# A change to a kernel

A Trainium2 kernel in Tile. Each change is traced through the code before it is run; then its result is given, and at the end why.

## The inputs

From the reference program:

~~~python
D_MODEL = 1024
BATCH = 1
SEQ = 1024
DEPTH = 1
CTX_LEN = 256
GRID_W = 64
EPS = 1e-6
N_MOD = 6
A_WIDTH = D_MODEL
A_GROUPS = 8
A_GROUP_DIM = A_WIDTH // A_GROUPS
A_CHUNK = 128
B_HEADS = 4
B_DK = D_MODEL // 2 // B_HEADS
B_DV = D_MODEL // B_HEADS
B_QK_WIDTH = B_HEADS * B_DK
B_V_WIDTH = B_HEADS * B_DV
GATE_RANK = 16
GATE_TEMP = 16.0
GLA_CHUNK = 64
D_FF = ((8 * D_MODEL // 3 + 255) // 256) * 256
IN_SIZES = (A_WIDTH, A_WIDTH, B_QK_WIDTH, B_QK_WIDTH, B_V_WIDTH, B_V_WIDTH,
            GATE_RANK, GATE_RANK, D_MODEL, D_MODEL)
kernel_name = "hybrid_gmlp_gla_diffusion_block"
_first_inputs = setup_inputs
_narrow_inputs = setup_inputs
~~~

The reference program's inputs, by name, type and shape:

~~~text
x: float32 [1, 1024, 1024]
c: float32 [1, 1024]
ctx: float32 [1, 256, 1024]
c_ctx: float32 [1024]
w_ada: float32 [1, 1024, 6144]
b_ada: float32 [1, 6144]
norm1_g: float32 [1, 1024]
w_in: float32 [1, 1024, 7200]
ln_v_g: float32 [1, 1024]
ln_v_b: float32 [1, 1024]
w_spatial: float32 [1, 8, 128, 128]
b_spatial: float32 [1, 8, 128]
w_alpha_f: float32 [1, 16, 512]
b_alpha_f: float32 [1, 512]
w_alpha_b: float32 [1, 16, 512]
b_alpha_b: float32 [1, 512]
gla_norm_g: float32 [1, 1024]
w_branch_a: float32 [1, 1024, 1024]
w_branch_b: float32 [1, 1024, 1024]
w_out: float32 [1, 1024, 1024]
norm2_g: float32 [1, 1024]
w_ffn_in: float32 [1, 1024, 5632]
w_ffn_out: float32 [1, 2816, 1024]
final_norm_g: float32 [1024]
~~~

## The kernel

This version passes the check below. Parts that the changes do not touch are left out, as marked.

~~~python
import itertools
from contextlib import ExitStack
import concourse.bass as bass
import concourse.tile as tile
from concourse import mybir
from concourse.masks import make_identity
from concourse._compat import with_exitstack
F32 = mybir.dt.float32
F32R = mybir.dt.float32r
U32 = mybir.dt.uint32
AF = mybir.ActivationFunctionType
ALU = mybir.AluOpType
AX = mybir.AxisListType
PSUM = bass.MemoryType.PSUM
P = 128
T = 1024
TC = 256
D = 1024
KT = D // P
NT = T // P
NTC = TC // P
HEADS = 4
DV = 256
EPS = 1e-6
C_U, C_V, C_Q, C_K, C_VV, C_R, C_AF, C_GA, C_GB = 0, 1024, 2048, 2560, 3072, 4096, 5120, 5152, 6176
DFF = 2816
NF = DFF // P
# ... lines 28 to 56 left out
):
# ... lines 58 to 62 left out
    cst = ctx.enter_context(tc.tile_pool(name="cst", bufs=1))
    slots = ctx.enter_context(tc.tile_pool(name="slots", bufs=40))
    wraw = ctx.enter_context(tc.tile_pool(name="wraw", bufs=3))
    wspl = ctx.enter_context(tc.tile_pool(name="wspl", bufs=4))
    scope = ctx.enter_context(ExitStack())
    small = scope.enter_context(tc.tile_pool(name="small", bufs=2))
    def next_small(name):
        nonlocal small
        scope.close()
        small = scope.enter_context(tc.tile_pool(name=name, bufs=2, reuse_waits="tile"))
    dram = ctx.enter_context(tc.tile_pool(name="dram", bufs=1, space=bass.MemoryType.DRAM))
    psm = ctx.enter_context(tc.tile_pool(name="psm", bufs=4, space=PSUM))
    psg = ctx.enter_context(tc.tile_pool(name="psg", bufs=4, space=PSUM))
    uid = [0]
    def nm(s):
        uid[0] += 1
        return f"{s}_{uid[0]}"
    def slot(shape, dt=F32):
        return slots.tile(shape, dt, tag="s", name=nm("s"))
    def bank(shape=(P, 512)):
        return psm.tile(list(shape), F32, tag="m", name=nm("m"))
    def gbank(shape=(P, 512)):
        return psg.tile(list(shape), F32, tag="g", name=nm("g"))
    def f(ap):
        return ap.bitcast(F32)
    ident = cst.tile([P, P], F32, name="ident")
    make_identity(nc, ident)
    prow_c = cst.tile([16, P], F32, name="prow_c")
    nc.sync.dma_start(prow_c[0:8, :], c[0].rearrange("(k p) -> k p", p=P))
    nc.sync.dma_start(prow_c[8:16, :], c_ctx.rearrange("(k p) -> k p", p=P))
    prow = cst.tile([48, P], F32, name="prow")
# ... lines 94 to 101 left out
    sel = cst.tile([1, 4], F32, name="sel")
    nc.vector.memset(sel[:, 0:2], 1.0)
    nc.vector.memset(sel[:, 2:4], 0.0)
    ones = cst.tile([P, P], F32, name="ones")
    nc.vector.memset(ones, 1.0)
    nhalf = cst.tile([P, 8], F32, name="nhalf")
    nc.vector.memset(nhalf, -0.5)
    mtmp = slot([P, 2, P])
    mask_up = cst.tile([P, P], U32, name="mask_up")
    mask_lo = cst.tile([P, P], U32, name="mask_lo")
# ... lines 112 to 133 left out
    cs = cst.tile([P, KT, 2], F32, name="cs")
# ... lines 135 to 138 left out
    cs4 = cst.tile([P, KT, 4], F32R, name="cs4")
    nc.vector.tensor_copy(cs4[:, :, 0:2], cs)
    nc.vector.tensor_sub(cs4[:, :, 2:4], cs, f(cs4[:, :, 0:2]))
    pcol = cst.tile([P, 48], F32, name="pcol")
    n1c, n2c, lngc, lnbc, glac = (pcol[:, 8 * i:8 * i + 8] for i in range(5))
    bac = (pcol[:, 40:44], pcol[:, 44:48])
    def rstd_of(ss, n, width):
        r = small.tile([P, 8], F32, tag="rstd", name=nm("rstd"), bufs=6)
        nc.vector.tensor_scalar(r[:, :n], ss, 1.0 / width, EPS, op0=ALU.mult, op1=ALU.add)
        nc.gpsimd.tensor_tensor(r[:, :n], r[:, :n], nhalf[:, :n], op=ALU.pow)
        return r
    def rms_scaled(xt, dst=None):
        if dst is None:
            dst = slot([P, D])
        ss = small.tile([P, 1], F32, tag="ss", name=nm("ss"), bufs=4)
        nc.scalar.activation(dst, xt, AF.Square, accum_out=ss)
        r = rstd_of(ss, 1, D)
        nc.vector.tensor_scalar(dst, xt, r[:, 0:1], None, op0=ALU.mult)
        return dst
    def modulate_T(xn_tiles, ks, dst, scale, shift, flip):
        n = P * len(xn_tiles)
        pt = gbank()
        for i, k in enumerate(ks):
            for j, xt in enumerate(xn_tiles):
                nc.tensor.transpose(pt[:, i * n + j * P:i * n + (j + 1) * P], xt[:, k * P:(k + 1) * P], ident)
        for i, k in enumerate(ks):
            src, hi_ap, lo_ap = pt[:, i * n:(i + 1) * n], dst(0, k), dst(1, k)
            raw = small.tile([P, 512], F32, tag="raw", name=nm("raw"), bufs=4)
            nc.scalar.activation(hi_ap, src, AF.Identity, bias=shift(k), scale=scale(k))
            nc.vector.tensor_scalar(raw[:, :n], src, scale(k), shift(k), op0=ALU.mult, op1=ALU.add)
            (nc.gpsimd if flip(k) else nc.vector).tensor_sub(lo_ap, raw[:, :n], f(hi_ap))
    class Fm:
        def __init__(self, halves=2):
            self.t = [[[] for _ in range(KT // 2)] for _ in range(2)]
            for _ in range(halves):
                self.more()
        def more(self):
            for part in range(2):
                for k in range(KT // 2):
                    self.t[part][k].append(slot([P, 2, 512], F32R))
        def get(self, part, k, t0, n):
            h, o = divmod(t0, 512)
            return self.t[part][k // 2][h][:, k % 2, o:o + n]
    def normed(xs, fm_get, scale, shift):
        for t0 in range(0, len(xs), 4):
            grp = xs[t0:t0 + 4]
            w = P * len(grp)
            each = 512 // w
            for k in range(0, KT, each):
                modulate_T(grp, range(k, k + each), lambda part, k: fm_get(part, k, t0 * P, w), scale, shift, lambda k: k % 2 == 1)
    hc = [[slot([P, 4, TC], F32R) for _ in range(2)] for _ in range(2)]
    def hc_get(part, k, t0, n):
        return hc[part][k // 4][:, k % 4, t0:t0 + n]
    lo_sub = [None]
    def split_w(raw, shape, pool=None):
        if pool is None:
            hi = wspl.tile(shape, F32R, tag="w", name=nm("whi"))
            lo = wspl.tile(shape, F32R, tag="w", name=nm("wlo"))
        else:
            hi, lo = slot(shape, F32R), slot(shape, F32R)
        nc.scalar.copy(hi, raw)
        lo_sub[0] = nc.vector.tensor_sub(lo, raw, f(hi)).ins
        return hi, lo
    def raw_w(shape):
        return wraw.tile(shape, F32, tag="r", name=nm("wr"))
    first = [None]
    def load_in_order(dst, src):
        if first[0] is None:
            first[0] = nc.sync.dma_start(dst, src).ins
        else:
            with tc.issue_after(first[0]):
                first[0] = nc.sync.dma_start(dst, src).ins
    nload = [0]
    def load_w(dst, src):
        nload[0] += 1
        if nload[0] <= 3:
            load_in_order(dst, src)
        else:
            with tc.issue_after(first[0]):
                nc.sync.dma_start(dst, src)
    def load_fm(w, c0):
        raw = raw_w([P, KT, P])
        load_w(raw, w[:, c0:c0 + P].rearrange("(k p) f -> p k f", p=P))
        return split_w(raw, [P, KT, P])
    PASS = ((0, 0), (0, 1), (1, 0))
    def mm_fm(ps, ws, get, t0, n, nk=KT):
        for k in range(nk):
            for i, (a, b) in enumerate(PASS):
                nc.tensor.matmul(ps, ws[a][:, k, :], get(b, k, t0, n), start=k == 0 and i == 0, stop=k == nk - 1 and i == 2)
    def tm_unit(w, c0, get, nt, evac):
        banks = [bank((P, 2, 256)) for _ in range(nt // 2)]
        for kh in range(2):
# ... lines 231 to 233 left out
            for tp, ps in enumerate(banks):
# ... lines 235 to 241 left out
                if kh == 1:
                    evac(ps, tp)
    def fm_unit(w, c0, get, evac, halves=(0, 1), ws=None):
        ws = ws or load_fm(w, c0)
        for h in halves:
            ps = bank()
            mm_fm(ps, ws, get, h * 512, 512)
            evac(ps, h)
        return ws
    def rows_of(src, n):
        tiles = []
        for t in range(n):
            xt = slot([P, D])
            load_in_order(xt, src[t * P:(t + 1) * P, :])
            tiles.append(xt)
        return tiles
# ... lines 258 to 283 left out
    def aft_evac(dst, ps):
        nc.scalar.copy(dst, ps)
        for d in range(2):
            sl = slice(64 * d + 32, 64 * d + 64)
            nc.vector.tensor_sub(dst[sl], ps[sl], f(dst[sl]))
# ... lines 289 to 298 left out
    sh1 = cst.tile([P, 8, 2], F32, name="sh1")
    s1 = cst.tile([P, 8, 2], F32, name="s1")
# ... lines 301 to 307 left out
    msk = small.tile([P, 2, 2], F32, tag="msk", name="msk", bufs=1)
# ... lines 309 to 329 left out
        def evac(ps, tp, h=h):
            if h == 0:
                xl.extend(rows_of(x, NT))
                xl[:4] = [rms_scaled(t) for t in xl[:4]]
            for j in range(2):
                nc.scalar.copy(vc[j][:, h, :], ps[:, j, :])
# ... lines 336 to 341 left out
    def log_gates(d, pieces):
# ... lines 343 to 357 left out
        lt = small.tile([P, T // 64], F32, tag="lt", name=nm("lt"), bufs=4)
        nc.vector.tensor_copy(lt, e.rearrange("p (c t) -> p c t", t=64)[:, :, 63 if d == 0 else 0])
        return e, gt, lt
    def gates(d, pieces):
        e, gt, lt = log_gates(d, pieces)
        e4 = e.rearrange("p (s c t) -> p s c t", c=2, t=64)[:, :, d, :]
        l2 = lt.rearrange("p (s c) -> p s c", c=2)[:, :, d]
        nc.vector.tensor_sub(e4, e4, l2.unsqueeze(2).to_broadcast([P, NT, 64]))
        nc.scalar.activation(gt, e, AF.Exp, scale=1.0 / 16)
        nc.scalar.activation(e, e, AF.Exp, scale=-1.0 / 16)
        return lt, gt, e
    def kv_products(kmat, sls, vs):
        ptr = gbank()
        kt = small.tile([P, 2, P], F32, tag="kt", name=nm("kt"), bufs=2)
        for j, sl in enumerate(sls):
            nc.tensor.transpose(ptr[:, j * P:(j + 1) * P], kmat[:, sl], ident)
        nc.scalar.copy(kt[:, :len(sls), :], ptr[:, :P * len(sls)])
        pkv = gbank((P, 2, DV))
        for j, vt in enumerate(vs):
            nc.tensor.matmul(pkv[:, j, :], kt[:, j, :], vt, start=j == 0, stop=True, skip_group_check=True)
        return pkv
    def seq(n):
        return slice(n * P, (n + 1) * P)
# ... lines 381 to 385 left out
    def proj(name, n=8):
        return [dram.tile([P, T], F32, name=f"{name}{i}", tag=f"{name}{i}") for i in range(n)]
    bd = proj("bd")
    def head_gates(h):
        eqs, eks, dec = [], [], []
        for d in range(2):
            lt, eq, ek = gates(d, [(h, aft[:, o:o + 512], o) for o in (0, 512)])
            eqs.append(eq)
            eks.append(ek)
            dc = small.tile([P, NT], F32, tag="dec", name=nm("dec"), bufs=4)
            nc.vector.tensor_add(dc[:, :NT - 1], lt[:, 1:2 * NT - 2:2], lt[:, 2:2 * NT:2])
            nc.vector.tensor_copy(dc[:, NT - 1:NT], lt[:, 0:1] if d == 0 else lt[:, 2 * NT - 1:2 * NT])
            nc.scalar.activation(dc, dc, AF.Exp, scale=1.0 / 16)
            dec.append(dc)
        return eqs, eks, dec
    def head_products(h, eqs, eks):
        def times(es, scale):
            def evac(ps, hf):
                for e in es:
                    sl = e[:, hf * 512:(hf + 1) * 512]
                    nc.vector.scalar_tensor_tensor(sl, ps, scale, sl, op0=ALU.mult, op1=ALU.mult)
            return evac
        v = [slot([P, 4, DV]) for _ in range(2)]
        tm_unit(w_in, C_VV + h * DV, hT.get, NT, lambda ps, tp: nc.scalar.copy(v[tp // 2][:, 2 * (tp % 2):2 * (tp % 2) + 2, :], ps))
        fm_unit(w_in, C_K + h * P, hT.get, times(eks, 1.0))
        fm_unit(w_in, C_Q + h * P, hT.get, times(eqs, float(P) ** -0.5))
        return v
    def head(h, qq, kk, dec, v, between):
        def vt(n):
            return v[n // 4][:, n % 4, :]
        last = [None]
        def in_order(emit):
            if last[0] is None:
                last[0] = emit().ins
            else:
                with tc.issue_after(last[0]):
                    last[0] = emit().ins
        store = [[slot([P, 4, DV]) for _ in range(2)] for _ in range(2)]
        def mst(d, n):
            return store[d][n // 4][:, n % 4, :]
        for d in range(2):
            n = (NT - 1) * d
            nc.vector.tensor_scalar(mst(d, n), sctx[h // 2][:, h % 2, d, :], dec[d][:, NT - 1:NT], None, op0=ALU.mult)
        groups = []
        for g in ((0, 1), (2, 3), (4, 5), (6,)):
            groups += [(0, g), (1, tuple(NT - 1 - n for n in g))]
        def keys_T(d, ns):
            ptr = gbank()
            kt = small.tile([P, 2, P], F32, tag="kt", name=nm("kt"), bufs=2)
            def emit():
                for j, n in enumerate(ns):
                    r = nc.tensor.transpose(ptr[:, j * P:(j + 1) * P], kk[d][:, seq(n)], ident)
                return r
            in_order(emit)
            nc.scalar.copy(kt[:, :len(ns), :], ptr[:, :P * len(ns)])
            return kt
        def advance(d, ns, kt):
            pkv = gbank((P, 2, DV))
            def emit():
                for j, n in enumerate(ns):
                    r = nc.tensor.matmul(pkv[:, j, :], kt[:, j, :], vt(n), start=j == 0, stop=True, skip_group_check=True)
                return r
            in_order(emit)
            for j, n in enumerate(ns):
                n2 = n + 1 - 2 * d
                t = small.tile([P, DV], F32, tag="nst", name=nm("nst"), bufs=3)
                nc.vector.tensor_add(t, pkv[:, j, :], mst(d, n))
                nc.vector.tensor_scalar(mst(d, n2), t, dec[d][:, min(n, n2):min(n, n2) + 1], None, op0=ALU.mult)
# ... lines 454 to 461 left out
        def scores(hf):
            for d, mask in ((0, mask_up), (1, mask_lo)):
                pa = gbank((P, 4, P))
                def emit():
                    for j in range(4):
                        sl = seq(4 * hf + j)
                        r = nc.tensor.matmul(pa[:, j, :], kk[d][:, sl], qq[d][:, sl], start=j == 0, stop=True, skip_group_check=True)
                    return r
# ... lines 470 to 473 left out
            att = small.tile([P, 4, P], F32, tag="raw", name=nm("att"), bufs=4)
            nc.vector.tensor_add(att.rearrange("p s i -> p (s i)"), attz[0], attz[1])
            return att
        def outputs(jp, att):
            po = gbank((P, 2, DV))
            def emit():
                for j in range(2):
                    n = 2 * jp + j
                    nc.tensor.matmul(po[:, j, :], qq[1][:, seq(n)], mst(1, n), start=j == 0, stop=False, skip_group_check=True)
                    nc.tensor.matmul(po[:, j, :], qq[0][:, seq(n)], mst(0, n), start=False, stop=False, skip_group_check=True)
                for j in range(2):
                    n = 2 * jp + j
                    r = nc.tensor.matmul(po[:, j, :], att[:, n % 4, :], vt(n), start=False, stop=True, skip_group_check=True)
                return r
            in_order(emit)
            on = small.tile([P, 2, DV], F32, tag="raw", name=nm("on"), bufs=4)
            ss = small.tile([P, 2], F32, tag="ss2", name=nm("ss2"))
            for j in range(2):
                nc.scalar.activation(on[:, j, :], po[:, j, :], AF.Square, accum_out=ss[:, j:j + 1])
            r = rstd_of(ss, 2, DV)
            for j in range(2):
                nc.scalar.activation(on[:, j, :], po[:, j, :], AF.Copy, scale=r[:, j:j + 1])
            return on
        def outputs_T(jp, on):
            pt = gbank((P, 2, DV))
            def emit():
                for fo in range(2):
                    for j in range(2):
                        r = nc.tensor.transpose(pt[:, fo, j * P:(j + 1) * P], on[:, j, fo * P:(fo + 1) * P], ident)
                return r
            in_order(emit)
            for fo in range(2):
                nc.vector.tensor_scalar(rb[fo][:, 2 * jp * P:2 * (jp + 1) * P], pt[:, fo, :], glac[:, 2 * h + fo:2 * h + fo + 1], None, op0=ALU.mult)
        atts = [scores(0), scores(1)]
        ons = []
        for jp in range(5):
            if jp < 4:
                ons.append(outputs(jp, atts[jp // 2]))
            if jp >= 1:
                outputs_T(jp - 1, ons[jp - 1])
        for fo in range(2):
            nc.sync.dma_start(bd[2 * h + fo], rb[fo])
    ev_bufs, banks = 7, (bank, gbank)
    last_pe = [None]
    def pe(ins):
        if last_pe[0] is not None:
            tc.add_manual_dep(ins.ins, last_pe[0].name, mybir.DependencyInfo(mybir.DependencyClass.NoSync, mybir.DependencyReason.DATA), reason="pe")
        last_pe[0] = ins.ins
        return ins
    def parts_of(raw, shape=(P, 2, 512)):
        hi, lo = slot(list(shape), F32R), slot(list(shape), F32R)
        nc.scalar.copy(hi, raw)
        nc.vector.tensor_sub(lo, raw, f(hi))
        return hi, lo
    def combined(op, xs, ys, eng):
        out = []
        for i, (a, b) in enumerate(zip(xs, ys)):
            o = slot([P, 2, 512])
            getattr(eng[i], op)(o, a, b)
            out.append(o)
        return out
    def moving(tiles):
        return [parts_of(t) for t in tiles]
    def block_T(blk, xns, t, get_bank, scale, shift):
        for j in range(2):
            blk[j][t] = [slot([P, 2, 512]) for _ in range(2)]
        for k in range(KT):
            pt = get_bank()
            for i in range(4):
                pe(nc.tensor.transpose(pt[:, i * P:(i + 1) * P], xns[i][:, k * P:(k + 1) * P], ident))
            dst = blk[k // 4][t][(k % 4) // 2][:, k % 2, :]
            if k % 2:
                nc.vector.tensor_scalar(dst, pt, scale(k), shift(k), op0=ALU.mult, op1=ALU.add)
            else:
                nc.scalar.activation(dst, pt, AF.Identity, bias=shift(k), scale=scale(k))
    def first_operands(op, blk):
        op["B11"], op["B21"] = moving(blk[0][0]), moving(blk[1][0])
    def other_operands(op, blk, after):
        b11, b21, b12, b22 = blk[0][0], blk[1][0], blk[0][1], blk[1][1]
        dve = (nc.vector, nc.vector)
        t3 = combined("tensor_sub", b22, b12, dve)
        op["T3"] = moving(t3)
        t2 = combined("tensor_add", t3, b11, dve)
        op["T2"] = moving(t2)
        after()
        op["T1"] = moving(combined("tensor_sub", b12, b11, dve))
        op["T4"] = moving(combined("tensor_sub", b21, t2, dve))
        op["B22"] = moving(b22)
    def weights(w, cols):
        got = []
        for c0 in cols:
            t = raw_w([P, KT, P])
            nc.sync.dma_start(t, w[:, c0:c0 + P].rearrange("(k p) f -> p k f", p=P))
            got.append(t)
        return got
    def weights_a(va):
        hi, lo = split_w(va, [P, KT, P])
        return {"A11": (hi[:, 0:4, :], lo[:, 0:4, :]), "A12": (hi[:, 4:8, :], lo[:, 4:8, :])}
    def weights_s(va, ga, ops, eng):
        a11, a12, a21, a22 = va[:, 0:4, :], va[:, 4:8, :], ga[:, 0:4, :], ga[:, 4:8, :]
        s32, s14 = slot([P, 2, 4, P]), slot([P, 2, 4, P])
        nc.vector.tensor_sub(s32[:, 0], a11, a21)
        nc.vector.tensor_sub(s32[:, 1], a22, s32[:, 0])
        eng.tensor_add(s14[:, 0], s32[:, 1], a11)
        eng.tensor_sub(s14[:, 1], a12, s32[:, 1])
        for t, names in ((s32, ("S3", "S2")), (s14, ("S1", "S4"))):
            hi, lo = parts_of(t, (P, 2, 4, P))
            for i, name in enumerate(names):
                ops[name] = hi[:, i], lo[:, i]
        both = slot([P, 2, 4, P], F32R)
        nc.scalar.copy(both[:, 0], a22)
        nc.vector.tensor_sub(both[:, 1], a22, f(both[:, 0]))
        ops["A22"] = both[:, 0], both[:, 1]
    def product(ps, wts, mov, start):
        for k in range(4):
            for i, (a, b) in enumerate(PASS):
                pe(nc.tensor.matmul(ps, wts[a][:, k, :], mov[k // 2][b][:, k % 2, :], start=start and k == 0 and i == 0, stop=k == 3 and i == 2, skip_group_check=True))
    def tmp(s):
        return small.tile([P, 512], F32, tag="ev", name=nm(s), bufs=ev_bufs)
    def ahead_1(q, op, get_bank):
        q["A"] = get_bank()
        product(q["A"], q["ops"]["A11"], op["B11"], True)
        if q.get("p1") is None:
            q["p1"] = tmp("p1")
        nc.scalar.copy(q["p1"], q["A"])
    def ahead_2(q, op):
        product(q["A"], q["ops"]["A12"], op["B21"], False)
    def others(q, op, sink, mid=None):
        ops, p1 = q["ops"], q["p1"]
        X, Y, q7, u3 = banks[1](), banks[1](), tmp("q7"), tmp("u3")
        product(X, ops["S3"], op["T3"], True)
        nc.scalar.copy(q7, X)
        if mid:
            mid()
        sink(1, 1, q["A"])
        product(X, ops["S2"], op["T2"], False)
        nc.vector.tensor_add(u3, X, p1)
        nc.gpsimd.tensor_sub(q7, u3, q7)
        product(Y, ops["S1"], op["T1"], True)
        nc.vector.tensor_add(u3, Y, u3)
        sink(2, 2, u3)
        product(X, ops["A22"], op["T4"], False)
        nc.vector.tensor_add(p1, X, p1)
        sink(2, 1, p1)
        product(Y, ops["S4"], op["B22"], False)
        nc.vector.tensor_add(q7, Y, q7)
        sink(1, 2, q7)
    def early_quads(op, todo, at, get_bank, p1s=None, between=None):
        pair = [{"ops": weights_a(*weights(todo[at + i][0], todo[at + i][1][:1])), "p1": p1s[i] if p1s else None} for i in range(2)]
        for q in pair:
            ahead_1(q, op, get_bank)
        if between:
            between()
        for q in pair:
            ahead_2(q, op)
        return pair
    def run_quads(op, todo, quads, hook=None):
        for fi, (w, cols, sink) in enumerate(todo):
            if fi < len(quads):
                if fi:
                    weights_s(*weights(w, cols), quads[fi]["ops"], nc.vector)
                others(quads[fi], op, sink)
            else:
                va, ga = weights(w, cols)
                q = {"ops": weights_a(va)}
                weights_s(va, ga, q["ops"], nc.gpsimd)
                ahead_1(q, op, banks[0])
                others(q, op, sink, lambda: (ahead_2(q, op), hook and hook(fi)))
    def half(t):
        return slice((t - 1) * 512, t * 512)
    def four():
        t = [slot([P, 2, 512]) for _ in range(2)]
        return [t[i // 2][:, i % 2, :] for i in range(4)]
    def wide(w, c0, op, sink, hook):
        sums = [slot([P, 2, 512]) for _ in range(2)]
        def load(i, j, kp):
            t = raw_w([P, 2, 512])
            k0 = (4 * j + 2 * kp) * P
            nc.sync.dma_start(t, w[k0:k0 + 2 * P, c0 + i * 512:c0 + (i + 1) * 512].rearrange("(k p) f -> p k f", p=P))
            return t
        def operand(name, kp):
            s = sums[kp]
            if name in ("A11", "A12", "A22"):
                t = load(int(name[1]) - 1, int(name[2]) - 1, kp)
            elif name == "S3":
                t, r = load(0, 0, kp), load(1, 0, kp)
                nc.vector.tensor_sub(s, t, r)
                t = s
            elif name == "S2":
                t = load(1, 1, kp)
                nc.vector.tensor_sub(s, t, s)
# ... lines 665 to 672 left out
        def product4(banks, name, mov, start, side=()):
            side = list(side)
            for kp in range(2):
                wts = operand(name, kp)
                for tt in range(4):
                    for kk in range(2):
                        for i, (a, b) in enumerate(PASS):
                            pe(nc.tensor.matmul(banks[tt], op[mov][kp][b][:, kk, tt * P:(tt + 1) * P], wts[a][:, kk, :], start=start and kp == 0 and kk == 0 and i == 0, stop=kp == 1 and kk == 1 and i == 2, skip_group_check=True))
                if kp == 0:
                    for s in side:
                        s()
            hook(name)
        def each(fn):
            return [lambda tt=tt: fn(tt) for tt in range(4)]
        A, X = [gbank() for _ in range(4)], [bank() for _ in range(4)]
# ... lines 688 to 694 left out
        Y = [gbank() for _ in range(4)]
        def u(tt):
            nc.vector.tensor_add(u3[tt], X[tt], p1[tt])
            nc.vector.tensor_sub(q7[tt], u3[tt], q7[tt])
        product4(Y, "S1", "T1", True, each(u))
        def c22(tt):
            nc.vector.tensor_add(u3[tt], Y[tt], u3[tt])
            sink(2, 2, tt, u3[tt])
        product4(X, "A22", "T4", False, each(c22))
        def c21(tt):
            nc.vector.tensor_add(p1[tt], X[tt], p1[tt])
            sink(2, 1, tt, p1[tt])
        product4(Y, "S4", "B22", False, each(c21))
        for tt in range(4):
            nc.vector.tensor_add(q7[tt], Y[tt], q7[tt])
            sink(1, 2, tt, q7[tt])
    def h_moving(j, t):
        return [(hT.t[0][2 * j + kp][t], hT.t[1][2 * j + kp][t]) for kp in range(2)]
    def h_raw(j, t):
        out = []
        for hi, lo in h_moving(j, t):
            o = slot([P, 2, 512])
            nc.vector.tensor_add(o, f(hi), f(lo))
            out.append(o)
        return out
    def in_place(op, dst, xs, ys):
        for d, a, b in zip(dst, xs, ys):
            getattr(nc.vector, op)(d, a, b)
    def h_first(op):
        b22, b12 = h_raw(1, 1), h_raw(0, 1)
        in_place("tensor_sub", b22, b22, b12)
        op["T3"] = moving(b22)
        return b22, b12
    def h_others(op, b22, b12, after):
        b11 = h_raw(0, 0)
        in_place("tensor_sub", b12, b12, b11)
        in_place("tensor_add", b11, b11, b22)
        op["T2"] = moving(b11)
        after()
        op["T1"] = moving(b12)
        b21 = h_raw(1, 0)
        in_place("tensor_sub", b21, b21, b11)
        op["T4"] = moving(b21)
    rd, ud, gbd, gad = proj("rd"), proj("ud"), proj("gbd"), proj("gad")
    vd = dram.tile([P, NT, D], F32, name="vd", tag="vd")
    def to_dram(dst, func):
        def sink(r, c, src):
            t = tmp("c11") if (r, c) == (1, 1) else src
            nc.scalar.activation(t, src, func)
            nc.sync.dma_start(dst[r - 1][:, half(c)], t)
        return sink
    def times_b(i):
        def sink(r, c, src):
            t, b = tmp("c11") if (r, c) == (1, 1) else src, tmp("b")
            nc.sync.dma_start(b, bd[i + r - 1][:, half(c)])
            nc.scalar.activation(t, src, AF.Silu)
            nc.gpsimd.tensor_mul(t, t, b)
            nc.sync.dma_start(rd[i + r - 1][:, half(c)], t)
        return sink
    todo = []
    for c0, dst, func in ((C_GB, gbd, AF.Sigmoid), (C_U, ud, AF.Gelu), (C_R, rd, None), (C_GA, gad, AF.Sigmoid)):
        for i in range(0, 8, 2):
            todo.append((w_in, (c0 + i * P, c0 + (i + 1) * P), to_dram(dst[i:i + 2], func) if func else times_b(i)))
    h_op = {"B11": h_moving(0, 0), "B21": h_moving(1, 0), "B22": h_moving(1, 1)}
    def ada_cols(chunk, dst):
        acc = slot([P, D])
# ... lines 761 to 767 left out
        for hf in range(2):
            pb = gbank((P, 4, P))
            nc.tensor.matmul(pb, ones, acc[:, hf * 512:(hf + 1) * 512], start=True, stop=True)
            t = small.tile([P, 4, P], F32, tag="raw", name=nm("adat"), bufs=4)
            nc.vector.tensor_mul(t, pb, ident.unsqueeze(1).to_broadcast([P, 4, P]))
            nc.vector.tensor_reduce(dst[:, 4 * hf:4 * hf + 4], t, axis=AX.X, op=ALU.add)
    mods = [cst.tile([P, 8], F32, name=f"mod{i}") for i in range(4)]
    ada = (step for i in range(4) for step in ada_cols(2 + i, mods[i]))
    ahead = head_gates(0)
    sctx = [slot([P, 2, 2, DV]) for _ in range(2)]
    for d in range(2):
        ek, _, lt = log_gates(d, [(h, aftc, h * TC) for h in range(HEADS)])
        left = small.tile([P, 2 * NT], F32, tag="left", name=nm("left"), bufs=1)
        l2, t2 = (a.rearrange("p (s c) -> p s c", c=2) for a in (lt, left))
        nc.vector.tensor_add(t2[:, :, d], l2[:, :, 0], l2[:, :, 1])
        nc.vector.tensor_copy(t2[:, :, 1 - d], l2[:, :, 1 - d])
        ek3 = ek.rearrange("p (c t) -> p c t", t=64)
        nc.vector.tensor_sub(ek3, left.unsqueeze(2).to_broadcast([P, 2 * NT, 64]), ek3)
        nc.scalar.activation(ek, ek, AF.Exp, scale=1.0 / 16)
        nc.vector.tensor_mul(ek, ek, kc.rearrange("p h t -> p (h t)"))
        dc = small.tile([P, HEADS], F32, tag="dcc", name=nm("dcc"))
        nc.scalar.activation(dc, t2[:, :, d].rearrange("p (h n) -> p h n", n=NTC)[:, :, 1 - d], AF.Exp, scale=1.0 / 16)
        order = (0, 1) if d == 0 else (1, 0)
        for h in range(HEADS):
            pkv = kv_products(ek, [seq(2 * h + n) for n in order], [vc[n][:, h, :] for n in order])
            m = small.tile([P, DV], F32, tag="nst", name=nm("nst"), bufs=3)
            nc.vector.tensor_scalar(m, pkv[:, 0, :], dc[:, h:h + 1], None, op0=ALU.mult)
            nc.vector.tensor_add(sctx[h // 2][:, h % 2, d, :], m, pkv[:, 1, :])
    v = head_products(0, *ahead[:2])
    quads, sums, p1s = [], [], []
    for h in range(HEADS):
        now, ahead = ahead, None
        def between():
            if h + 1 < HEADS:
                global_next.append(head_gates(h + 1))
                return
            p1s.extend(four())
            for at in range(0, 4, 2):
                quads.extend(early_quads(h_op, todo, at, bank, p1s[at:at + 2]))
            sums.extend(h_first(h_op))
            global_next.append(None)
        global_next = []
        head(h, *now, v, between)
        ahead = global_next[0]
        if ahead:
            v = head_products(h + 1, *ahead[:2])
            [next(ada, None) for _ in range(11)]
    p1t = slot([P, 2, 512])
    quads.extend(early_quads(h_op, todo, 4, gbank, [p1t[:, i, :] for i in range(2)]))
    h_others(h_op, *sums, lambda: weights_s(*weights(*todo[0][:2]), quads[0]["ops"], nc.vector))
    def split_act(raw):
        hi, lo = slot([P, T], F32R), slot([P, T], F32R)
        nc.scalar.copy(hi, raw)
        nc.vector.tensor_sub(lo, raw, f(hi))
        return hi, lo
    def act_get(lst):
        return lambda part, k, t0, n: lst[k][part][:, t0:t0 + n]
    def row_of(col):
        row = slot([P, D])
        for hf in range(2):
            pb = gbank((P, 4, P))
            for j in range(4):
                k = 4 * hf + j
                nc.tensor.matmul(pb[:, j, :], col[:, k:k + 1].to_broadcast([P, P]), ident, start=j == 0, stop=True, skip_group_check=True)
            nc.vector.tensor_copy(row[:, hf * 512:(hf + 1) * 512], pb.rearrange("p j i -> p (j i)"))
        return row
    next_small("small_h")
    run_quads(h_op, todo, quads)
    KH = NF // 2
    lh, rh = slice(0, 512), slice(512, 1024)
    wsum = [{n: dram.tile([P, 512], F32, name=f"ws{n}{k}", tag=f"ws{n}{k}") for n in ("T1", "T2", "T3", "T4")} for k in range(KH)]
    def weight_sums():
        for k in range(KH):
            top, low = slot([P, D]), slot([P, D])
            nc.sync.dma_start(top, w_ffn_out[k * P:(k + 1) * P, :])
            nc.sync.dma_start(low, w_ffn_out[(k + KH) * P:(k + KH + 1) * P, :])
            b11, b12, b21, b22 = top[:, lh], top[:, rh], low[:, lh], low[:, rh]
            nc.vector.tensor_sub(b12, b22, b12)
            nc.vector.tensor_add(b11, b12, b11)
            nc.vector.tensor_sub(b22, b22, b11)
            nc.vector.tensor_sub(b21, b21, b11)
            for n, t in (("T3", b12), ("T2", b11), ("T1", b22), ("T4", b21)):
                nc.sync.dma_start(wsum[k][n], t)
            yield
    wsums = weight_sums()
    stats = cst.tile([P, NT, 2, 6], F32, name="bst")
    def v_sink(r, c, tt, src):
        t = tmp("c11") if (r, c) == (1, 1) else src
        nc.scalar.activation(t, src, AF.Gelu)
        n = 4 * (c - 1) + tt
        nc.vector.bn_stats(stats[:, n, r - 1, :], t)
        nc.sync.dma_start(vd[:, n, half(r)], t)
    wide(w_in, C_V, h_op, v_sink, lambda p: p in ("S3", "A12", "S2", "S1") and next(wsums, None))
    next_small("small_g")
    def row512(name):
        return small.tile([P, 512], F32, tag="raw", name=nm(name), bufs=7)
# ... lines 864 to 884 left out
    mv = small.tile([P, NT, 2], F32, tag="mv", name="mv", bufs=1)
# ... lines 886 to 888 left out
    shift = small.tile([P, NT], F32, tag="shift", name="shift", bufs=1)
# ... lines 890 to 916 left out
        def evac(ps, hf):
            sl = slice(hf * 512, (hf + 1) * 512)
            t = row512("sgb")
            nc.sync.dma_start(t, gbd[fo][:, sl])
            nc.vector.tensor_mul(t, ps, t)
            nc.sync.dma_start(ybd[fo][:, sl], t)
        ws, nxt = nxt, load_fm(*((w_branch_b, (fo + 1) * P) if fo + 1 < KT else (w_branch_a, 0)))
        fm_unit(w_branch_b, fo * P, act_get(bs), evac, ws=ws)
        mix(fo)
    def out_weights(n):
        cols = slice(n * 512, (n + 1) * 512)
        parts = []
        for kp in range(KT // 2):
            raw = raw_w([P, 2, 512])
            nc.sync.dma_start(raw, w_out[kp * 256:(kp + 1) * 256, cols].rearrange("(k p) f -> p k f", p=P))
            parts.append(split_w(raw, [P, 2, 512], pool=True))
        return parts
    yF = Fm()
    for fo in range(KT):
        def evac(ps, hf):
            sl = slice(hf * 512, (hf + 1) * 512)
            t, yb = row512("sga"), row512("yb")
            nc.sync.dma_start(t, gad[fo][:, sl])
            nc.sync.dma_start(yb, ybd[fo][:, sl])
            nc.vector.tensor_mul(t, ps, t)
            nc.vector.tensor_add(t, t, yb)
            hi, lo = (yF.get(part, fo, hf * 512, 512) for part in range(2))
            nc.scalar.copy(hi, t)
            nc.vector.tensor_sub(lo, t, f(hi))
        ws, nxt = nxt, load_fm(w_branch_a, (fo + 1) * P) if fo + 1 < KT else None
# ... lines 947 to 950 left out
    for _ in wsums:
# ... lines 952 to 956 left out
    x2d = [dram.tile([P, D], F32, name=f"x2d{tt}", tag=f"x2d{tt}") for tt in range(NT)]
    x2, xns = [], []
    def project(n, tt, wo):
        cols = slice(n * 512, (n + 1) * 512)
# ... lines 961 to 982 left out
    f_blk, f_op = [[None, None], [None, None]], {}
    f_scale, f_shift = (lambda k: s2[:, k:k + 1]), (lambda k: sh2[:, k:k + 1])
# ... lines 985 to 990 left out
    actd = [dram.tile([P, T], F32, name=f"actd{fi}", tag=f"actd{fi}") for fi in range(NF)]
    sk = [slot([P, 2, 512]) for _ in range(KH // 2 + 1)]
    def act_q(k, t):
        return actd[k][:, rh if t else lh]
    def w_q(k, n):
        return w_ffn_out[k * P:(k + 1) * P, rh if n else lh]
    nraw = [0]
    def raw_tile(*srcs):
        nraw[0] += 1
        t = raw_w([P, 2, 512]) if nraw[0] % 2 else wspl.tile([P, 2, 512], F32, tag="w", name=nm("wr2"))
        for i, src in enumerate(srcs):
            nc.sync.dma_start(t[:, i, :], src)
        return t
# ... lines 1004 to 1011 left out
            t, r = raw_tile(act_q(k, 0), wsum[k]["T3"]), tmp("a21")
# ... lines 1013 to 1016 left out
            t = raw_tile(act_q(k2, 1), wsum[k]["T2"])
# ... lines 1018 to 1020 left out
            t = raw_tile(act_q(k, 0), wsum[k]["T1"])
            nc.vector.tensor_add(t[:, 0, :], t[:, 0, :], s)
        elif name == "P4":
            t = raw_tile(act_q(k2, 1), wsum[k]["T4"])
# ... lines 1025 to 1028 left out
    def prepared(name):
        t = operands(name, 0)
        for k in range(KH):
            t, now = operands(name, k + 1) if k + 1 < KH else None, t
            yield parts_of(now)
    gen, early = prepared("P1"), []
    def act_sink(fi):
        keep = {}
        def sink(r, c, src):
            if r == 2:
                nc.scalar.activation(src, src, AF.Silu)
            keep[r, c] = src
            if (3 - r, c) in keep:
                dst = keep[2, 1] if c == 1 else keep[1, 2]
                nc.vector.tensor_mul(dst, keep[1, c], keep[2, c])
                nc.sync.dma_start(actd[fi][:, half(c)], dst)
        return sink
    def f_hook(fi):
        nonlocal g2r
        if fi == NF - 1:
            g2r = row_of(g2)
            early.append(next(gen))
    g2r = None
    todo = [(w_ffn_in, (fi * P, DFF + fi * P), act_sink(fi)) for fi in range(NF)]
    quads = early_quads(f_op, todo, 0, gbank, None, lambda: block_T(f_blk, xns[4:], 1, bank, f_scale, f_shift))
    quads += early_quads(f_op, todo, 2, gbank)
    other_operands(f_op, f_blk, lambda: weights_s(*weights(*todo[0][:2]), quads[0]["ops"], nc.vector))
    run_quads(f_op, todo, quads, f_hook)
    def quarter(gen, banks, start, side=(), per=2):
        side = list(side)
        for k, o in enumerate(gen):
            for tt in range(4):
                for i, (a, b) in enumerate(PASS):
                    pe(nc.tensor.matmul(banks[tt], o[b][:, 0, tt * P:(tt + 1) * P], o[a][:, 1, :], start=start and k == 0 and i == 0, stop=k == KH - 1 and i == 2, skip_group_check=True))
            if k >= 1:
                for _ in range(per):
                    if side:
                        side.pop(0)()
        for s in side:
            s()
    def residual(tt):
        xt = slot([P, D])
        nc.sync.dma_start(xt, x2d[tt])
        return xt
    def join(xt, sl, src):
        t = tmp("gj")
        nc.vector.tensor_mul(t, src, g2r[:, sl])
        nc.vector.tensor_add(xt[:, sl], xt[:, sl], t)
    def finish(tt):
        xt = fin[tt]
        ss = small.tile([P, 2], F32, tag="ss", name=nm("ss"), bufs=4)
        for i, sl in enumerate((lh, rh) if tt < 4 else (rh, lh)):
            nc.scalar.activation(junk, xt[:, sl], AF.Square, accum_out=ss[:, i:i + 1])
        nc.vector.tensor_add(ss[:, 0:1], ss[:, 0:1], ss[:, 1:2])
        r = rstd_of(ss[:, 0:1], 1, D)
        for sl in (lh, rh):
            nc.vector.scalar_tensor_tensor(xt[:, sl], xt[:, sl], r[:, 0:1], fng[:, sl], op0=ALU.mult, op1=ALU.mult)
            nc.sync.dma_start(out[tt * P:(tt + 1) * P, sl], xt[:, sl])
    fin, got = {}, {}
    def later(fn, *tiles):
        return [lambda tt=tt: fn(tt) for tt in range(4)]
    A, X = [gbank() for _ in range(4)], [bank() for _ in range(4)]
# ... lines 1091 to 1098 left out
    def c11(tt):
        fin[tt] = residual(tt)
        join(fin[tt], lh, A[tt])
    quarter(prepared("P6"), X, False, later(c11), 1)
    u3 = four()
    Y = [gbank() for _ in range(4)]
    def u3_of(tt):
        nc.vector.tensor_add(u3[tt], X[tt], p1[tt])
    def u2_of(tt):
        nc.vector.tensor_sub(q7[tt], u3[tt], q7[tt])
        join(fin[tt], rh, q7[tt])
    quarter(prepared("P5"), Y, True, later(u3_of) + later(u2_of), 1)
    def c22(tt):
        fin[4 + tt] = residual(4 + tt)
        nc.vector.tensor_add(u3[tt], Y[tt], u3[tt])
        join(fin[4 + tt], rh, u3[tt])
    gen3, o = prepared("P3"), []
    quarter(prepared("P4"), X, False, later(c22) + [lambda: o.append(next(gen3))] * 3, 1)
    def c21(tt):
        nc.vector.tensor_add(p1[tt], X[tt], p1[tt])
        join(fin[4 + tt], lh, p1[tt])
        finish(4 + tt)
    side, step = later(c21), 5
    def last_product(tt, ks):
        for k in ks:
            for i, (a, b) in enumerate(PASS):
                pe(nc.tensor.matmul(Y[tt], o[k][b][:, 0, tt * P:(tt + 1) * P], o[k][a][:, 1, :], start=False, stop=k == KH - 1 and i == 2, skip_group_check=True))
# ... lines 1126 to 1137 left out
_INS = [
# ... lines 1139 to 1142 left out
_OUTS = [((1, 1024, 1024), "float32")]
def kernel(**inputs):
# ... lines 1145 to 1151 left out
    for name in _INS:
        a = _np.ascontiguousarray(inputs[name])
        arrays[f"in_{name}_dram"] = a
        args.append(nc.dram_tensor(f"in_{name}_dram", a.shape, _mybir.dt.from_np(a.dtype), kind="ExternalInput").ap())
    for i, (shape, dtype) in enumerate(_OUTS):
        dt = _mybir.dt.from_np(_np.dtype(dtype))
        args.append(nc.dram_tensor(f"out_{i}_dram", shape, dt, kind="ExternalOutput").ap())
# ... lines 1159 to 1164 left out
~~~

## The check

Each version is built for the chip and then run in the instruction-level simulator with its race detector on. The run must end, and the outputs must be finite and agree with the reference within bounds. A version can fail by a data race, a semaphore race, a deadlock, NaN or inf, wrong values, a read of memory that it has not written, or a refusal by the build. The simulator fills memory that was never written with NaN and refuses most reads of bytes that still belong to an earlier tile. Tile gives a tile its slot at its first write; tiles of one tag take their slots in the order in which the code first writes them, while other ready work may be reordered; a deadlock over slots is found when the kernel is built. The race detector takes semaphore waits and drains, with what follows from them, as order. Queue order serves between TensorE's matmuls and transposes, except in the row-tile case below; on another engine it does not order a compute instruction's write after an earlier compute instruction's read, whatever the distance. It also counts as data races, when nothing orders them, two engines on one PSUM bank and 32-partition quadrant, reads included; two matmuls from different row tiles of one tiling mode into one bank and quadrant; and two Pool instructions in which different Q7 cores both read or both write the same 16 partitions, the cores being counted from each operand's start partition. A wait on an engine's compute instruction covers its earlier compute instructions. Most reads of SBUF or PSUM bytes last written under another tensor's name are refused, padding included.

## Change 1, to the kernel above

~~~diff
--- before.py
+++ after.py
@@ -410,7 +410,7 @@
         fm_unit(w_in, C_K + h * P, hT.get, times(eks, 1.0))
         fm_unit(w_in, C_Q + h * P, hT.get, times(eqs, float(P) ** -0.5))
         return v
-    def head(h, qq, kk, dec, v, between):
+    def head(h, qq, kk, dec, v, between, step):
         def vt(n):
             return v[n // 4][:, n % 4, :]
         last = [None]
@@ -511,6 +511,7 @@
                 ons.append(outputs(jp, atts[jp // 2]))
             if jp >= 1:
                 outputs_T(jp - 1, ons[jp - 1])
+            step()
         for fo in range(2):
             nc.sync.dma_start(bd[2 * h + fo], rb[fo])
     ev_bufs, banks = 7, (bank, gbank)
@@ -548,17 +549,25 @@
                 nc.scalar.activation(dst, pt, AF.Identity, bias=shift(k), scale=scale(k))
     def first_operands(op, blk):
         op["B11"], op["B21"] = moving(blk[0][0]), moving(blk[1][0])
-    def other_operands(op, blk, after):
+    def in_place(op, dst, xs, ys):
+        for d, a, b in zip(dst, xs, ys):
+            getattr(nc.vector, op)(d, a, b)
+    def f_sums(op, blk):
         b11, b21, b12, b22 = blk[0][0], blk[1][0], blk[0][1], blk[1][1]
-        dve = (nc.vector, nc.vector)
-        t3 = combined("tensor_sub", b22, b12, dve)
-        op["T3"] = moving(t3)
-        t2 = combined("tensor_add", t3, b11, dve)
-        op["T2"] = moving(t2)
-        after()
-        op["T1"] = moving(combined("tensor_sub", b12, b11, dve))
-        op["T4"] = moving(combined("tensor_sub", b21, t2, dve))
+        t = combined("tensor_sub", b22, b12, (nc.vector, nc.vector))
+        op["T3"] = moving(t)
+        yield
+        in_place("tensor_add", t, t, b11)
+        op["T2"] = moving(t)
+        yield
+        in_place("tensor_sub", b12, b12, b11)
+        op["T1"] = moving(b12)
+        yield
+        in_place("tensor_sub", b21, b21, t)
+        op["T4"] = moving(b21)
+        yield
         op["B22"] = moving(b22)
+        yield
     def weights(w, cols):
         got = []
         for c0 in cols:
@@ -572,18 +581,30 @@
     def weights_s(va, ga, ops, eng):
         a11, a12, a21, a22 = va[:, 0:4, :], va[:, 4:8, :], ga[:, 0:4, :], ga[:, 4:8, :]
         s32, s14 = slot([P, 2, 4, P]), slot([P, 2, 4, P])
-        nc.vector.tensor_sub(s32[:, 0], a11, a21)
-        nc.vector.tensor_sub(s32[:, 1], a22, s32[:, 0])
-        eng.tensor_add(s14[:, 0], s32[:, 1], a11)
-        eng.tensor_sub(s14[:, 1], a12, s32[:, 1])
-        for t, names in ((s32, ("S3", "S2")), (s14, ("S1", "S4"))):
+        def split(t, names):
             hi, lo = parts_of(t, (P, 2, 4, P))
             for i, name in enumerate(names):
                 ops[name] = hi[:, i], lo[:, i]
+        def sums14():
+            eng.tensor_add(s14[:, 0], s32[:, 1], a11)
+            eng.tensor_sub(s14[:, 1], a12, s32[:, 1])
+        nc.vector.tensor_sub(s32[:, 0], a11, a21)
+        nc.vector.tensor_sub(s32[:, 1], a22, s32[:, 0])
+        if eng is nc.gpsimd:
+            sums14()
+        split(s32, ("S3", "S2"))
+        yield
+        if eng is nc.vector:
+            sums14()
+        split(s14, ("S1", "S4"))
         both = slot([P, 2, 4, P], F32R)
         nc.scalar.copy(both[:, 0], a22)
         nc.vector.tensor_sub(both[:, 1], a22, f(both[:, 0]))
         ops["A22"] = both[:, 0], both[:, 1]
+        yield
+    def whole(*gens):
+        for _ in zip(*gens):
+            pass
     def product(ps, wts, mov, start):
         for k in range(4):
             for i, (a, b) in enumerate(PASS):
@@ -606,18 +627,23 @@
         if mid:
             mid()
         sink(1, 1, q["A"])
+        yield
         product(X, ops["S2"], op["T2"], False)
         nc.vector.tensor_add(u3, X, p1)
         nc.gpsimd.tensor_sub(q7, u3, q7)
+        yield
         product(Y, ops["S1"], op["T1"], True)
         nc.vector.tensor_add(u3, Y, u3)
         sink(2, 2, u3)
+        yield
         product(X, ops["A22"], op["T4"], False)
         nc.vector.tensor_add(p1, X, p1)
         sink(2, 1, p1)
+        yield
         product(Y, ops["S4"], op["B22"], False)
         nc.vector.tensor_add(q7, Y, q7)
         sink(1, 2, q7)
+        yield
     def early_quads(op, todo, at, get_bank, p1s=None, between=None):
         pair = [{"ops": weights_a(*weights(todo[at + i][0], todo[at + i][1][:1])), "p1": p1s[i] if p1s else None} for i in range(2)]
         for q in pair:
@@ -627,18 +653,28 @@
         for q in pair:
             ahead_2(q, op)
         return pair
-    def run_quads(op, todo, quads, hook=None):
+    def quad_pair(op, todo, quads, at, sums=None):
+        ws = [weights_s(*weights(*todo[at + i][:2]), quads[at + i]["ops"], nc.vector) for i in range(2)]
+        steps = [others(quads[at + i], op, todo[at + i][2]) for i in range(2)]
+        def run(gens):
+            for g in gens:
+                next(g)
+        run(ws)
+        run(steps)
+        for i in range(4):
+            if sums:
+                next(sums)
+            if i == 1:
+                run(ws)
+            run(steps)
+    def run_quads(op, todo, at, hook=None):
         for fi, (w, cols, sink) in enumerate(todo):
-            if fi < len(quads):
-                if fi:
-                    weights_s(*weights(w, cols), quads[fi]["ops"], nc.vector)
-                others(quads[fi], op, sink)
-            else:
+            if fi >= at:
                 va, ga = weights(w, cols)
                 q = {"ops": weights_a(va)}
-                weights_s(va, ga, q["ops"], nc.gpsimd)
+                whole(weights_s(va, ga, q["ops"], nc.gpsimd))
                 ahead_1(q, op, banks[0])
-                others(q, op, sink, lambda: (ahead_2(q, op), hook and hook(fi)))
+                whole(others(q, op, sink, lambda: (ahead_2(q, op), hook and hook(fi))))
     def half(t):
         return slice((t - 1) * 512, t * 512)
     def four():
@@ -717,24 +753,27 @@
             nc.vector.tensor_add(o, f(hi), f(lo))
             out.append(o)
         return out
-    def in_place(op, dst, xs, ys):
-        for d, a, b in zip(dst, xs, ys):
-            getattr(nc.vector, op)(d, a, b)
-    def h_first(op):
+    def h_sums(op):
         b22, b12 = h_raw(1, 1), h_raw(0, 1)
         in_place("tensor_sub", b22, b22, b12)
         op["T3"] = moving(b22)
-        return b22, b12
-    def h_others(op, b22, b12, after):
-        b11 = h_raw(0, 0)
+        yield
+        b11, op["T2"] = [], []
+        for i, (hi, lo) in enumerate(h_moving(0, 0)):
+            b11.append(slot([P, 2, 512]))
+            nc.vector.tensor_add(b11[i], f(hi), f(lo))
+            yield
+            nc.vector.tensor_add(b22[i], b22[i], b11[i])
+            yield
+            op["T2"].append(parts_of(b22[i]))
+            yield
         in_place("tensor_sub", b12, b12, b11)
-        in_place("tensor_add", b11, b11, b22)
-        op["T2"] = moving(b11)
-        after()
         op["T1"] = moving(b12)
+        yield
         b21 = h_raw(1, 0)
-        in_place("tensor_sub", b21, b21, b11)
+        in_place("tensor_sub", b21, b21, b22)
         op["T4"] = moving(b21)
+        yield
     rd, ud, gbd, gad = proj("rd"), proj("ud"), proj("gbd"), proj("gad")
     vd = dram.tile([P, NT, D], F32, name="vd", tag="vd")
     def to_dram(dst, func):
@@ -794,7 +833,7 @@
             nc.vector.tensor_scalar(m, pkv[:, 0, :], dc[:, h:h + 1], None, op0=ALU.mult)
             nc.vector.tensor_add(sctx[h // 2][:, h % 2, d, :], m, pkv[:, 1, :])
     v = head_products(0, *ahead[:2])
-    quads, sums, p1s = [], [], []
+    quads, sums, p1s = [], h_sums(h_op), []
     for h in range(HEADS):
         now, ahead = ahead, None
         def between():
@@ -804,17 +843,19 @@
             p1s.extend(four())
             for at in range(0, 4, 2):
                 quads.extend(early_quads(h_op, todo, at, bank, p1s[at:at + 2]))
-            sums.extend(h_first(h_op))
+            next(sums)
             global_next.append(None)
+        t2_steps = [2, 2, 1, 1, 0]
+        def step():
+            if h + 1 == HEADS:
+                for _ in range(t2_steps.pop(0)):
+                    next(sums)
         global_next = []
-        head(h, *now, v, between)
+        head(h, *now, v, between, step)
         ahead = global_next[0]
         if ahead:
             v = head_products(h + 1, *ahead[:2])
             [next(ada, None) for _ in range(11)]
-    p1t = slot([P, 2, 512])
-    quads.extend(early_quads(h_op, todo, 4, gbank, [p1t[:, i, :] for i in range(2)]))
-    h_others(h_op, *sums, lambda: weights_s(*weights(*todo[0][:2]), quads[0]["ops"], nc.vector))
     def split_act(raw):
         hi, lo = slot([P, T], F32R), slot([P, T], F32R)
         nc.scalar.copy(hi, raw)
@@ -832,7 +873,9 @@
             nc.vector.tensor_copy(row[:, hf * 512:(hf + 1) * 512], pb.rearrange("p j i -> p (j i)"))
         return row
     next_small("small_h")
-    run_quads(h_op, todo, quads)
+    quad_pair(h_op, todo, quads, 0, itertools.chain((None,), sums, (None,)))
+    quad_pair(h_op, todo, quads, 2)
+    run_quads(h_op, todo, 4)
     KH = NF // 2
     lh, rh = slice(0, 512), slice(512, 1024)
     wsum = [{n: dram.tile([P, 512], F32, name=f"ws{n}{k}", tag=f"ws{n}{k}") for n in ("T1", "T2", "T3", "T4")} for k in range(KH)]
@@ -1050,10 +1093,14 @@
             early.append(next(gen))
     g2r = None
     todo = [(w_ffn_in, (fi * P, DFF + fi * P), act_sink(fi)) for fi in range(NF)]
-    quads = early_quads(f_op, todo, 0, gbank, None, lambda: block_T(f_blk, xns[4:], 1, bank, f_scale, f_shift))
-    quads += early_quads(f_op, todo, 2, gbank)
-    other_operands(f_op, f_blk, lambda: weights_s(*weights(*todo[0][:2]), quads[0]["ops"], nc.vector))
-    run_quads(f_op, todo, quads, f_hook)
+    p1s = four()
+    quads = early_quads(f_op, todo, 0, gbank, p1s[:2], lambda: block_T(f_blk, xns[4:], 1, bank, f_scale, f_shift))
+    quads += early_quads(f_op, todo, 2, gbank, p1s[2:])
+    sums = f_sums(f_op, f_blk)
+    next(sums)
+    quad_pair(f_op, todo, quads, 0, sums)
+    quad_pair(f_op, todo, quads, 2)
+    run_quads(f_op, todo, 4, f_hook)
     def quarter(gen, banks, start, side=(), per=2):
         side = list(side)
         for k, o in enumerate(gen):
~~~

### Trace

1. The hunks, in order.
 - `head` gains a `step` argument, called once per `jp` trip, five times per head.
 - `f_sums` replaces `other_operands`, as a generator on slots (tag "s").
 - `weights_s` becomes a two-part generator over `s32`, `s14`, `both` (tag "s") and reads `va`, `ga` (tag "r").
 - `others` becomes a generator with five yields. It touches X, Y from `banks[1]` and the tmps of tag "ev".
 - `quad_pair` is new and interleaves two quads. `run_quads` starts at `at`.
 - `h_sums` replaces `h_first` and `h_others`.
 - The head loop advances `h_sums`. The early quads 4 and 5, with `p1t`, are dropped.
 - The h and f call sites use `quad_pair` for quads 0 to 3. The f call site takes its p1 tiles from `four()`.

2. Step counts for h. `h_sums` yields after T3 (1), then three times for each of two halves (6), then after T1 and after T4, which makes 9. `between` takes 1 at h = 3. `t2_steps = [2, 2, 1, 1, 0]` takes 6 over jp = 0..4. Two remain. The call passes `itertools.chain((None,), sums, (None,))`, so the four `next(sums)` calls give None, T1, T4, None. Could a product be emitted before its operand? i = 0 runs S2·T2, with T2 complete. i = 1 makes T1 and then runs S1·T1. i = 2 makes T4 and then runs A22·T4. i = 3 runs S4·B22, and B22 is already in `h_op`. No StopIteration and no KeyError arises. The place where `head` calls `between` is in left out lines. The counts assume it comes before the jp loop.

3. Step counts for f. `f_sums` yields five times. One `next` makes T3, and the four in `quad_pair` make T2, T1, T4 and B22 in the order in which they are used. `if sums:` is true for a generator and for a chain.

4. Algebra of the new in-place forms. In `h_sums`, b22 first becomes b22-b12 (T3), and then `nc.vector.tensor_add(b22[i], b22[i], b11[i])` makes it T2. T1 is b12-b11 with b11 untouched, and T4 is b21-b22 with b22 now T2. The old code built T2 in b11 and subtracted that, so the values agree. In `f_sums`, b12 is overwritten only after T3 has read it, and b21 after `first_operands` split it. T4 subtracts t, which is T2. The values hold.

5. PSUM in `quad_pair` for h. The four early A tiles take the four "m" banks. X and Y of two quads come from `gbank`, and the order of first writes is X0, X1, Y0, Y1: four tiles for `bufs=4`. Nothing else needs a "g" bank while these are live. For f the early A tiles come from `gbank`. Whether `banks` is exchanged by then is in left out lines, so nothing is rested on it.

6. Tag "ev", seven buffers. For h a pair holds q7 twice, c11 twice and u3 twice at the most, which is six. The p1 tiles come from `four()`, so they survive `next_small`. This closes on `ev_bufs, banks = 7, (bank, gbank)`.

7. Tag "r". The pool line is `wraw = ctx.enter_context(tc.tile_pool(name="wraw", bufs=3))`, and `raw_w` gives no override. `quad_pair` opens with

 `ws = [weights_s(*weights(*todo[at + i][:2]), quads[at + i]["ops"], nc.vector) for i in range(2)]`

 `weights_s` is now a generator, so its body waits for `next`. Its arguments are evaluated at once, however, and `weights` is a plain function that calls `raw_w` and `nc.sync.dma_start(t, ...)` per column. For at = 0 the writes in code order are va0, ga0, va1, ga1. These are four first writes into three slots, with no reader of any of them between.

8. When does one of the first three become free? The readers of va0 are `nc.vector.tensor_sub(s32[:, 0], a11, a21)` in part one, then `eng.tensor_add(s14[:, 0], s32[:, 1], a11)` and `eng.tensor_sub(s14[:, 1], a12, s32[:, 1])`. With `eng` equal to `nc.vector` the last two run after the first yield, which is in `if i == 1: run(ws)`. ga0 holds a22, which `nc.scalar.copy(both[:, 0], a22)` and the subtraction after it read, also in part two. va1 has the same late readers in `ws[1]`. So no slot is free until some part-two instruction has run.

9. Could the scheduler bring part two of quad 0 forward, ahead of the blocked ga1 load? Its inputs va0, ga0 and `s32` of quad 0 can be ready. But its output `s14` of quad 0 is a new tile of tag "s", and tiles of one tag are first written in code order. That order in `quad_pair` starts as follows:
 - `s32` of quad 0, hi and lo of its split;
 - `s32` of quad 1, hi and lo of its split;
 - at i = 1 only, `s14` of quad 0, its hi and lo, then `both`.

 So `s14` of quad 0 cannot get a slot before `s32` of quad 1 has been written.

10. What does `s32` of quad 1 need? Its first write is `nc.vector.tensor_sub(s32[:, 0], a11, a21)` with a21 = `ga[:, 0:4, :]`, that is ga1. The other way to free ga0 goes through `both` of quad 0, which comes even later in tag "s". The way to free va1 goes through `s14` of quad 1, later still. The cycle closes:
 - ga1 waits for the release of va0, ga0 or va1;
 - va0 waits for its read that writes `s14` of quad 0;
 - that tile waits behind the first write of `s32` of quad 1;
 - that write waits for ga1.

 The number of "s" slots does not matter, since the edge is one of order.

11. Did the old code have the same pressure? It called `weights_s` as a plain function directly after `weights`, so two raw tiles were live and both were read to the end before the next pair was loaded. Three slots were enough. In the new `run_quads`, `weights` is followed by `whole(weights_s(...))`, so two live tiles again suffice. Only `quad_pair` keeps four.

12. The remaining places. `in_place` is now defined before its users. `step` in the generator expression for `ada` has its own scope. `combined` is still used by `f_sums`. Both arms of `weights_s` call `sums14()` exactly once. `itertools` is imported. The new elementwise instructions have SBUF operands starting at partition 0 on VectorE, which is legal. `quad_pair` for 2 and 3 and the f pairs repeat the four-tile demand of step 7, so each would stall in the same way.

13. Weighing. Counts, algebra, "g" banks in h and "ev" tiles close. The "r" tag does not: four raw tiles must be live together in three slots, and the order of tag "s" shuts off the only early release. It holds on every schedule and shows when slots are assigned in the build, before any race or value could appear. The forecast is a deadlock over slots at the first `quad_pair(h_op, ...)`.

Verdict before the run: it deadlocks (chance of passing: 4 in 100).

### Result

The version deadlocked.

~~~text
DeadlockException: Deadlock detected!
Tile wr_781_4115 (needed by I-4116, InstDMACopy from kernel.py::575) is waiting for a slot of tag 'r' of pool 'wraw' (bufs=3); all of that tag's slots are held by wr_778_4109, wr_779_4111, wr_780_4113.
If the tiles on a line above must be live at the same time, raise bufs= for their tag or give some of them another tag.
  line 1206, in kernel: with _tile.TileContext(nc) as tc:
~~~

## Trying a fix

Steps 7 to 10 found this: `wr_781_4115` is the fourth raw load, ga1, and `wr_778_4109`, `wr_779_4111`, `wr_780_4113` are va0, ga0, va1, filling `bufs=3`. Quad two's raw tiles can take space elsewhere; tag "w" of `wspl` is idle throughout `quad_pair`, and using it adds no space.

~~~diff
--- before.py
+++ after.py
@@ -569,8 +569,8 @@
         op["B22"] = moving(b22)
         yield
-    def weights(w, cols):
+    def weights(w, cols, pool=wraw, tag="r"):
         got = []
         for c0 in cols:
-            t = raw_w([P, KT, P])
+            t = pool.tile([P, KT, P], F32, tag=tag, name=nm("wr"))
             nc.sync.dma_start(t, w[:, c0:c0 + P].rearrange("(k p) f -> p k f", p=P))
             got.append(t)
@@ -655,5 +655,5 @@
         return pair
     def quad_pair(op, todo, quads, at, sums=None):
-        ws = [weights_s(*weights(*todo[at + i][:2]), quads[at + i]["ops"], nc.vector) for i in range(2)]
+        ws = [weights_s(*weights(*todo[at + i][:2], *((wraw, "r"), (wspl, "w"))[i]), quads[at + i]["ops"], nc.vector) for i in range(2)]
         steps = [others(quads[at + i], op, todo[at + i][2]) for i in range(2)]
         def run(gens):
~~~

Each pair now holds two "r" tiles in three slots and two "w" tiles in four; the early A11/A12 splits were last read in `ahead_2`, before the pair. Tile size stays 4 KiB, so no pool grows. All four pairs, h and f, are covered. The risk is tag "s": a count gives about 38 of 40 at the T4 step in h and at the B22 step in f, with left-out holders uncounted. Passing looks likely. Chance of passing: 82 in 100.

The patched version passed the check.

The run confirms the cause and the forecast: with quad two's raw tiles in tag "w", all four `quad_pair` calls build, and the check passes; the patched version was not run on a chip. The patch cures the fault and keeps the whole change. In each pair it takes two of the four "w" slots: later loads and splits of that tag may now have to wait for those raw tiles. The "s" total of about 38 remains a count that left-out holders could raise.

## Why change 1 failed

The rule comes from what is known of the allocator: tiles of one tag are first written in code order, and a slot is free only after the last access to its tile, here its last reader. A generator delays its body but not its arguments, so the loads came early while the readers after the first `yield` stayed late. Before the change `weights_s` was a plain function and ran to its end before the next quad's `weights`, so only two raw tiles had to be live at a time.

On a chip. The build stops while the instructions are being ordered, so no program exists and nothing reaches a chip.

The trace in hindsight. The forecast was right, and steps 7 to 10 decided it. Step 9's list leaves out the T1 tiles that `next(sums)` makes before `run(ws)` at i = 1, which does not alter the cycle. Step 2's place of `between` and step 4's split of b21 rested on left-out lines, and step 5 left its f side open for the same reason. Step 5's claim that nothing else needs a "g" bank agrees with the printed bodies that `quad_pair` runs for h: only X and Y of `others` come from `gbank`. The pass of the patched version settles in the simulator the step counts, the in-place sums, the banks and the "ev" tiles, which it keeps. That the other `quad_pair` calls would stall too was not run.

To carry over. When a helper becomes a generator, check which arguments are still evaluated at once, count the loads live before its last readers run against `bufs`, and see whether those readers write tiles queued behind one that needs the blocked load.
